# A change to a kernel

A Trainium2 kernel in raw Bass. Each change is traced through the code before it is run; then its result is given, and at the end why.

## The inputs

From the reference program:

~~~python
D_MODEL = 1024
BATCH = 1
SEQ = 256
DEPTH = 1
PLE_DIM = 256
N_DIFF_HEADS = 8
DIFF_HEAD_DIM = 64
DIFF_V_DIM = 2 * DIFF_HEAD_DIM
N_RET_HEADS = 4
RET_KEY_DIM = 128
RET_VAL_DIM = 2 * RET_KEY_DIM
D_FF = 4 * D_MODEL
Q_BLOCK = 128
RET_CHUNK = 128
EPS = 1e-6
DIFF_QK_W = N_DIFF_HEADS * 2 * DIFF_HEAD_DIM
DIFF_V_W = N_DIFF_HEADS * DIFF_V_DIM
RET_QK_W = N_RET_HEADS * RET_KEY_DIM
RET_V_W = N_RET_HEADS * RET_VAL_DIM
IN_SPLITS = (DIFF_QK_W, DIFF_QK_W, DIFF_V_W,
             RET_QK_W, RET_QK_W, RET_V_W, RET_V_W,
             D_MODEL, D_MODEL)
D_IN = sum(IN_SPLITS)
D_MIX = D_MODEL
MLA_HEADS = 8
MLA_NOPE = 64
MLA_ROPE = 32
MLA_V = 64
MLA_Q_RANK = 384
MLA_KV_RANK = 256
ROPE_BASE = 10000.0
MOBA_HEADS = 8
MOBA_HEAD_DIM = 64
MOBA_BLOCK = 256
MOBA_TOPK = 3
D_FF_2 = 2816
FFN_RES = 0.5
NEG_INF = -1e30
IN_SPLITS_2 = (MLA_Q_RANK, MLA_KV_RANK, MLA_ROPE,
             MOBA_HEADS * MOBA_HEAD_DIM, MOBA_HEADS * MOBA_HEAD_DIM, MOBA_HEADS * MOBA_HEAD_DIM)
def setup_inputs(seed=0):
    out = dict(first_inputs(seed))
    for name, value in second_inputs(seed + 1).items():
        if name != "x":
            out[name + "_2"] = value
    return out
def setup_inputs(seed=0):
    import zlib
    import numpy as np
    out = dict(_drawn_inputs(seed))
    spreads = {}
    factors = {'g_mix': 2.747,
     'lam_k1': 4.012,
     'lam_q2': 4.191,
     'g_diff_sub': 6.138,
     'g_ret_sub': 8.0,
     'g_mlp': 3.106,
     'g_ple': 200.0,
     'ffn1_norm_2': 6.52,
     'mix_norm_2': 6.453,
     'mla_q_norm_2': 8.0,
     'mla_kv_norm_2': 8.0,
     'ffn2_norm_2': 7.572,
     'final_norm_2': 20.45}
    for name, (base, spread) in spreads.items():
        noise = np.random.default_rng([zlib.crc32(name.encode()), seed]).standard_normal(out[name].shape)
        drawn = base * np.exp(spread * noise) if base else spread * noise
        out[name] = __import__('jax').numpy.asarray(drawn.astype(out[name].dtype))
    for name, factor in factors.items():
        out[name] = (out[name] * factor).astype(out[name].dtype)
    return out
~~~

## The kernel

This version passes the check below. Parts that the changes do not touch are left out, as marked.

~~~python
import math
from contextlib import ExitStack
import numpy as np
import concourse.bass as bass
from concourse import mybir
P = 128
D, TB, SEQ = 1024, 2, 256
KT = D // P
EPS = 1e-6
BIG = 1e30
RAW_SLOTS, HI_SLOTS = 6, 4
UNIT = 2048
# ... lines 13 to 22 left out
SUB = 256
# ... lines 24 to 36 left out
       (QR + KVR + ROPE + 1024, 512)]
O2_ROWS = (2, 3, 0, 1)
CB_IN2, CB_UQ, CB_UKV = IN_CB, IN_CB + len(IN2), IN_CB + len(IN2) + 2
ACC = {name: n for n, name in enumerate(["bd", "br", "out", "ff", "pg", "f1", "o2", "f2"])}
NORMS = ["mix", "mlp", "ple", "mid", "ffn1", "mix2", "ffn2", "final"]
NORM_X = {"mlp": "out", "ple": "ff", "mid": "pg", "mix2": "f1", "ffn2": "o2", "final": "f2"}
SQ = {item: n for n, item in enumerate(
    [(name, tb) for name in NORMS[:3] for tb in range(TB)]
    + [(name, tb) for tb in range(TB) for name in ("mid", "ffn1")]
    + [(name, tb) for name in NORMS[5:] for tb in range(TB)])}
def unit_width(u):
    if U0["in2"] <= u < U0["in2"] + 2:
        return 4 * QR
    if U0["in2"] + 2 <= u < U0["in2"] + 4:
        return 4 * (KVR + ROPE)
    if U0["uq"] <= u < U0["ukv"]:
        return 3 * QR
    return UNIT
def work_batches():
    order = [("mix", 0, 0), ("mix", 1, 0), ("mix", 0, 1), ("mix", 1, 1)]
    for k in range(IN_CB):
        if 6 <= k < 14:
            order += [("v", k - 6)]
        if k == IN_CB - 1:
            order += [("ya", 0, 0)]
        if 12 <= k:
            order += [("rv", k - 12)]
    order += [("ya", 0, 1)]
    order += [("ya", 1, h) for h in range(2)]
    order += [("yr", tb, h) for tb in range(TB) for h in range(2)]
    order += [("m", tb, h) for tb in range(TB) for h in range(2)]
    order += [("mlp", tb, h) for tb in range(TB) for h in range(2)]
    order += [("p",)]
    order += [("ff", 0, tb) for tb in range(TB)]
    order += [("ple", tb, h) for tb in range(TB) for h in range(2)]
# ... lines 72 to 78 stand in the diff
            order += [(kind + "v", j)]
    order += [("ffn2", tb, h) for tb in range(TB) for h in range(2)]
    order += [("f2", i, tb) for i in (0, FF2 // SUB - 1) for tb in range(TB)]
    return {name: n for n, name in enumerate(order)}
def score_maps():
    order = [("d", 0, 0), ("d", 0, 1)]
    for k in range(6, IN_CB):
        if k - 5 < DH:
            order += [("d", k - 5, 0), ("d", k - 5, 1)]
        if 11 <= k < 15:
            order += [("r", k - 11)]
    order += [("b", h) for h in range(BH)] + [("l", h) for h in range(MH)]
    return {name: n for n, name in enumerate(order)}
WB, SM = work_batches(), score_maps()
SRC = {name: 4 * n for n, name in enumerate(["ya", "m", "final"])}
GAIN = {"c": 32, "final": 48}
X_SUM = {"mlp": "out", "ple": "ff", "ffn1": "pg", "mix2": "f1", "ffn2": "o2"}
X_HALF = {name: TB * n for n, name in enumerate(X_SUM)}
COLUMN = {"mix": 0, "mlp": 32, "ple": 40, "ffn1": 48, "mid": 56, "mix2": 64, "ffn2": 72, "yr": 80}
BLOCKS = 4
SOFT = {("d", h, c): 2 * h + c for h in range(DH) for c in range(2)}
SOFT.update({("b", h): 2 * DH + h for h in range(BH)})
SOFT.update({("l", h): 2 * DH + BH + h for h in range(MH)})
SPLIT, LOW, _n, _m = {}, {}, 0, 0
for _name in WB:
    if _name[0] in COLUMN:
        SPLIT[_name], LOW[_name] = _n, _m
        _n, _m = _n + BLOCKS, _m + BLOCKS - 1
    elif _name[0] in ("p", "ya", "m", "ff", "f1", "f2", "cq", "ckv"):
        SPLIT[_name] = _n
        _n += 1
TURNED = {"f1": 0, "f2": FF2 // SUB - 2}
BY_VEC = (0, 1, 2, 3, 6, 7)
POOL_LOW = (1, 2, 3, 4, 6, 7, 8, 9, 10, 11, 12, 13)
def copies(cb):
# ... lines 114 to 116 left out
def two_blocks(nc, x_d, p_d, g_mix, w_in, lam_q1, lam_k1, lam_q2, lam_k2, g_diff, g_ret, w_bd, w_br, w_out,
# ... lines 118 to 150 left out
    hA_both = sb("hA", [P, KT, 2, SEQ], f32r)
    hA = [hA_both[:, :, s, :] for s in range(2)]
    hB = [sb(f"hB_{s}", [P, KT, SEQ], f32r) for s in ("hi", "lo")]
# ... lines 154 to 161 left out
    vjunk = sb("vjunk", [P, P], bf16)
    rjunk = sb("rjunk", [P, RV], bf16)
    rsm = sb("rsm", [P, 32, TB])
    arena = -(-at[0] // 512) * 512
    def lay(start, *parts):
        out = []
        for name, shape, *dt in parts:
            out.append(sb(name, shape, dt[0] if dt else f32, start))
            start += -(-4 * int(np.prod(shape[1:])) // 32) * 32
        assert start <= nc.sbuf_usable_end, (name, start)
        return out
    qaT, kaT, va, qrT, krT, vr, gr, ga, yr, sT0, sT1 = lay(
        arena, ("qaT", [P, DH, SEQ]), ("kaT", [P, DH, SEQ]), ("va", [P, TB, D]), ("qrT", [P, RH, SEQ]),
        ("krT", [P, RH, SEQ]), ("vr", [P, TB, D]), ("gr", [P, TB, D]), ("ga", [P, TB, D]),
        ("yr", [P, TB, D]), ("sT0", [P, 384]), ("sT1", [P, 384]))
    (gg,) = lay(arena, ("gg", [P, TB, D]))
    qk_tm = lay(named["yr"], ("qk_tm0", [P, TB, HALF]), ("qk_tm1", [P, TB, HALF]))
    lam_v, lam_w = lay(named["ga"], ("lam_v", [P, 4, DHD]), ("lam_w", [P, 2, DHD]))
    L, aT0, aT1, bias0, bias1 = lay(named["hB_hi"], ("L", [P, 4, 384]), ("aT0", [P, 384]), ("aT1", [P, 384]),
                                    ("bias0", [P, 384]), ("bias1", [P, 384]))
    decay0, decay1 = lay(named["bias1"] + 4 * 384, ("decay0", [P, 384]), ("decay1", [P, 384]))
    aT, bias, decay, sT = [aT0, aT1], [bias0, bias1], [decay0, decay1], [sT0, sT1]
    fT0, fT1, act_r, act_f, pl_s, sg, pT0, pT1, p_sb, gain_mid, fE0, fE1 = lay(
        arena, ("fT_hi", [P, 4, SEQ], f32r), ("fT_lo", [P, 4, SEQ], f32r), ("act_r", [P, TB, HALF]),
        ("act_f", [P, TB, HALF]), ("pl_s", [P, TB, D]), ("sg", [P, TB, D]),
        ("pT_hi", [P, 2, SEQ], f32r), ("pT_lo", [P, 2, SEQ], f32r), ("p_sb", [P, TB, 256]), ("gain_mid", [P, D]),
        ("fE_hi", [P, 4, SEQ], f32r), ("fE_lo", [P, 4, SEQ], f32r))
    fT, pT, fE = [fT0, fT1], [pT0, pT1], [fE0, fE1]
    act_T, relu_T = lay(named["fE_lo"] + 16 * SEQ, ("act_T", [P, 2, SEQ]), ("relu_T", [P, 4, SEQ]))
    (mix_t,) = lay(named["va"], ("mix_t", [P, TB, D]))
    (mq_tm, mk_tm, mv, mqT, mkT, cq, ckv, q_tm, k_tm, v_tm, qT, kT, pos_k, posdist, kr) = lay(
        arena, ("mq_tm", [P, TB, 512]), ("mk_tm", [P, TB, 512]), ("mv", [P, TB, 512]), ("mqT", [P, 4, SEQ]),
        ("mkT", [P, 4, SEQ]), ("cq", [P, TB, QR]), ("ckv", [P, TB, KVR + ROPE]),
        ("q_tm", [P, TB, MH, MQ]), ("k_tm", [P, TB, MH, MQ]), ("v_tm", [P, TB, MH, MV]),
        ("qT", [MQ, MH, SEQ]), ("kT", [MQ, MH, SEQ]), ("pos_k", [P, SEQ]), ("posdist", [P, 384]),
# ... lines 197 to 202 stand in the diff
                                  ("ang", [P, TB, 16]), ("turns_", [P, TB, 16]))
    pos_ki, pos_qi, pos_q, freq = lay(named["turns_"] + 4 * TB * 16, ("pos_ki", [P, SEQ], i32), ("pos_qi", [P, TB], i32),
                                      ("pos_q", [P, TB]), ("freq", [P, 16]))
    (xg,) = lay(named["qT"], ("xg", [P, TB, D]))
    ctx = ExitStack()
    bank = [ctx.enter_context(nc.psum_tensor(f"bank{i}", [P, HALF], f32)) for i in range(8)]
    acc = lambda tb, c: bank[2 * tb + c]
    proj = lambda cb, tb: bank[2 * (cb % 2) + tb]
    up = lambda tb, i=1: bank[4 + tb if i else tb]
    score = lambda name: bank[4 + SM[name] % 2]
    work = lambda name: bank[6 + WB[name] % 2]
    first_bank = lambda n: bank[6][:, n * P:(n + 1) * P] if n < 2 else bank[3][:, (n - 2) * P:(n - 1) * P]
    last_sum = lambda c0: bank[6] if c0 > HALF else acc(1, c0 // HALF)
    sems = {}
    def sem(name):
        sems[name] = ctx.enter_context(nc.semaphore(name))
        return sems[name]
    raw_in = [sem(f"raw_in{s}") for s in range(RAW_SLOTS)]
    first_in = [sem(f"first_in{n}") for n in range(6)]
    zeros_ready = sem("zeros_ready")
    first_hi, first_lo, first_turned = sem("first_hi"), sem("first_lo"), sem("first_turned")
    nhalf_ready, act_warm = sem("nhalf_ready"), sem("act_warm")
    hi_ready = sem("hi_ready")
    lo_ready = sem("lo_ready")
    unit_used = sem("unit_used")
    x_in = [sem(f"x_in{n}") for n in range(4)]
    p_in, ident_in, mask_in, lam_in, gd_in = (sem(n) for n in ("p_in", "ident_in", "mask_in", "lam_in", "gd_in"))
    gain_in, mid_in = sem("gain_in"), sem("mid_in")
    g_in = [sem(f"g_in{n}") for n in range(3)]
    g_zero, g_turned, g_ready = sem("g_zero"), sem("g_turned"), sem("g_ready")
    half_sum, norm_lo = sem("half_sum"), sem("norm_lo")
    rs2_ready = sem("rs2_ready")
    decay_in, pos_in = [sem("decay_in0"), sem("decay_in1")], sem("pos_in")
    square_sum = sem("square_sum")
    rstd_ready = sem("rstd_ready")
    mid_ready = sem("mid_ready")
    src_ready = sem("src_ready")
    work_done = sem("work_done")
    work_out = [sem("work_out0"), sem("work_out1")]
    split_hi = sem("split_hi")
    proj_done, proj_out = sem("proj_done"), sem("proj_out")
    qk_turned = sem("qk_turned")
    acc_done, acc_out = sem("acc_done"), sem("acc_out")
    relu_turned, f_hi, f_ready = sem("relu_turned"), sem("f_hi"), sem("f_ready")
    act_turned, turned_hi, turned_lo = sem("act_turned"), sem("turned_hi"), sem("turned_lo")
    up_done, act_ready, up_out = sem("up_done"), sem("act_ready"), sem("up_out")
    score_done, score_out = sem("score_done"), sem("score_out")
    bias_ready = sem("bias_ready")
    exp_ready = sem("exp_ready")
    ysq, rsq = sem("ysq"), sem("rsq")
    ystd, rstd_r, cstd = sem("ystd"), sem("rstd_r"), sem("cstd")
    gates_ready = sem("gates_ready")
    yr_src = sem("yr_src")
    lam_prod, lam_exp = sem("lam_prod"), sem("lam_exp")
    pl_done, pl_out, pg_sig = sem("pl_done"), sem("pl_out"), sem("pg_sig")
    csq, c_src = sem("csq"), sem("c_src")
    pos_ready, ang_ready, trig_ready = sem("pos_ready"), sem("ang_ready"), sem("trig_ready")
    rot_ready, kr_ready = sem("rot_ready"), sem("kr_ready")
    heads_done = sem("heads_done")
# ... lines 262 to 268 stand in the diff
    x_gain, mean_part, mean_ready, scaled = (sem(n) for n in ("x_gain", "mean_part", "mean_ready", "scaled"))
    out_done = sem("out_done")
    def unit_view(buf, n, cols):
        return buf[:, 0:n * cols].rearrange("p (t n) -> p t n", n=cols)
    block = ctx.enter_context(nc.Block())
    @block.sync
    def _(sp):
        def load(u, pieces, turns=0):
            if u >= RAW_SLOTS:
                sp.wait_ge(unit_used, u - RAW_SLOTS + 1 + 12 * turns)
            for dst, w in pieces:
                sp.dma_start(dst, w).then_inc(raw_in[u % RAW_SLOTS], 16)
        def narrow(u, w, kt0, n, c0, cols, turns=0):
            view = unit_view(raw[u % RAW_SLOTS], n, cols)
            h = -(-n // 2)
            load(u, [(view[:, a:b, :], w[(kt0 + a) * P:(kt0 + b) * P, bass.ds(c0, cols)]
                      .rearrange("(t p) n -> p t n", p=P)) for a, b in ((0, h), (h, n))], turns)
        def wide(u, w, row0, turns=0):
            view = unit_view(raw[u % RAW_SLOTS], 2, D)
            load(u, [(view[:, j, :], w[bass.ds(row0 + j * P, P), :]) for j in range(2)], turns)
        def gate_up(u, w_g, w_u, kt0, c0, turns=0):
            view = unit_view(raw[u % RAW_SLOTS], 4, 2 * SUB)
            load(u, [(view[:, :, s * SUB:(s + 1) * SUB], w[kt0 * P:(kt0 + 4) * P, bass.ds(c0, SUB)]
                      .rearrange("(t p) n -> p t n", p=P)) for s, w in enumerate((w_g, w_u))], turns)
        def load_x(tb, c):
            cols = slice(c * HALF, (c + 1) * HALF)
            sp.dma_start(x[:, tb, cols], x_d[tb * P:(tb + 1) * P, cols]).then_inc(x_in[2 * tb + c], 16)
        def load_piece(n):
            u, t, k = (0, n, 1) if n < 4 else (1, 2 * (n - 4), 2)
            view = unit_view(raw[u], 4, HALF)[:, t:t + k, :]
            row = (4 * u + t) * P
            sp.dma_start(view, w_in[row:row + k * P, 0:HALF].rearrange("(t p) n -> p t n", p=P)).then_inc(first_in[n], 16)
        load_x(0, 0)
        load_piece(0)
        load_piece(1)
        load_x(1, 0)
# ... lines 305 to 362 left out
    def rows_of(name):
        kind, b = name[0], work(name)
        if kind == "p":
            return [t[:, :, :] for t in pT], b[:, :].rearrange("p (k t) -> p k t", t=SEQ)
        if kind == "ckv":
            return [t[:, 3:5, :] for t in cT], b[:, :].rearrange("p (k t) -> p k t", t=SEQ)
        if kind in ("ff", "f1", "f2"):
            tb, k0, n, pair = name[2], 0 if kind == "ff" else 2 * (name[1] % 2), 4 if kind == "ff" else 2, fT
        elif kind == "cq":
            tb, k0, n, pair = name[1], 0, 3, cT
# ... lines 373 to 383 left out
    def _(pe):
# ... lines 385 to 390 left out
        def products(outs, h, kt0, n, tb, u, cols, first, last, du=0, t0=0, operand=None):
# ... lines 392 to 408 left out
        def turn(name, blocks, dw=0):
            work_free(WB[name], dw)
            col = 0
            for blk in blocks:
                rows, cols = blk.shape[0], blk.shape[-1]
                mm = pe.transpose(work(name)[0:cols, col:col + rows], blk, ident)
                col += rows
            mm.then_inc(work_done, 1)
        def turned(name, dw=0):
            n = WB[name]
            pe.wait_ge(work_out[n % 2], n // 2 + 1 + dw)
        def block_ready(name, n):
            if n < BLOCKS - 1:
                pe.wait_ge(norm_lo, LOW[name] + n + 1)
            else:
                turned(name)
        def turn_rows(name, buf, tb, halves=range(2)):
            for h in halves:
# ... lines 427 to 432 left out
                turn((name, tb, h), [buf[:, tb, (4 * h + j) * P:(4 * h + j + 1) * P] for j in range(4)])
        def src_turn(name, tb):
            turn_rows(name, x if name in X_SUM else src, tb)
        def narrow_block(out, name, u, tb, cols, middle=None):
# ... lines 437 to 443 left out
        def scores(name, q, k, h):
# ... lines 445 to 448 left out
            pe.matmul(b[:, P:384], q[:, h, P:SEQ], k[:, h, :], start=True, stop=True).then_inc(score_done, 1)
# ... lines 450 to 463 left out
        def ret_scores(h):
# ... lines 465 to 468 left out
            pe.matmul(b[:, 0:SEQ], krT[:, h, 0:P], qrT[:, h, :], start=True, stop=True)
            pe.matmul(b[:, SEQ:384], krT[:, h, P:SEQ], qrT[:, h, P:SEQ], start=True, stop=True)\
# ... lines 471 to 475 left out
        def mix_turn(tb, half):
            pe.wait_ge(x_in[2 * tb + half], 16)
            turn(("mix", tb, half), [x[:, tb, (4 * half + j) * P:(4 * half + j + 1) * P] for j in range(4)])
# ... lines 479 to 561 left out
        def square_product(name, h, u0, operand, before=None, steps=()):
            steps = dict(steps)
            for tb in range(TB):
                acc_free(name, tb)
                for j in range(4):
                    if j % 2 == 0 and operand not in COLUMN:
                        turned((operand, tb, j // 2))
# ... lines 569 to 595 left out
        def ff_turn(name, i, done, cols, di=0, blocks=range(TB)):
            for tb in blocks:
                pe.wait_ge(up_out, done - 1 + tb + 2 * di)
                turn((name, i, tb), [act_f[:, tb, j * P:(j + 1) * P] for j in range(cols // P)], di)
# ... lines 600 to 613 left out
        turn(("p",), [p_sb[:, tb, k * P:(k + 1) * P] for k in range(2) for tb in range(TB)])
# ... lines 615 to 626 left out
        def relu_wide(i):
            u = U0["ff"] + 2 + 4 * (i - 1)
            for j in range(2):
                pe.wait_ge(lo_ready, u + j + 1)
                for f in range(4):
# ... lines 632 to 639 left out
                    for t in range(4):
                        at, kt = t * HALF + f * P, 4 * j + t
                        lo = w_lo[(u + j) % RAW_SLOTS][:, at:at + P]
                        mm = pe.matmul(out[:, 0:SEQ], lo, hA[0][:, kt, :], start=False, stop=(j, t) == (1, 3),
# ... lines 644 to 647 left out
        def relu_down(i, tb, j):
            if i == 0:
                turned(("ff", 0, tb))
# ... lines 651 to 666 left out
        def ple_product(tb):
            if tb:
                pe.wait_ge(pl_out, 1)
            turned(("p",))
# ... lines 671 to 673 left out
        for tb in range(TB):
# ... lines 675 to 685 left out
        def gated(name, norm, base):
            u, n = U0[name], FF2 // SUB
            ff_up0(u, norm)
            def down(v, i, tb, r=0, first=False, last=False):
                if i in (0, n - 1):
                    turned((name, i, tb))
# ... lines 692 to 719 left out
            else:
                pe.wait_ge(turned_lo, TURNED[name] + i - 1)
                turned((name, i, 1))
                pe.wait_ge(lo_ready, v + 4)
                for c0, c1 in LAST:
                    out = last_sum(c0)[:, 0:c1 - c0]
                    for w, k0 in ((v + 2, 2 * ((i - 1) % 2)), (v + 3, 2 * (i % 2))):
                        for t in range(2):
                            todo = product([out], fT, k0 + t, 1, w, t * D + c0)
                            for m, (o, a, b) in enumerate(todo):
                                mm = pe.matmul(o, a, b, start=c0 > HALF and (w, t, m) == (v + 2, 0, 0),
                                               stop=(w, t, m) == (v + 3, 1, 2))
                    mm.then_inc(last_half, 1)
        gated("f1", "ffn1", DFF // HALF)
        def head_scores(kind, h):
            if kind == "b":
                half = slice(h % 2 * BD, h % 2 * BD + BD)
                scores(("b", h), mqT[half], mkT[half], h // 2)
            else:
                scores(("l", h), qT, kT, h)
        def pair(kind, j, beside, between=None):
            if between:
                between()
            else:
                for h in (2 * j + 2, 2 * j + 3):
                    head_scores(kind, h)
            for h in (2 * j, 2 * j + 1):
                m = SOFT[kind, h]
                pe.wait_ge(a_ready, m - 2 * DH + 1)
                turn((kind + "a", h), [L[:, m % 4, b * P:(b + 1) * P] for b in range(3)])
            beside()
            name = (kind + "v", j)
            b = work(name)
            work_free(WB[name])
            for h in (2 * j, 2 * j + 1):
                turned((kind + "a", h))
                v = [mv[:, tb, h * BD:(h + 1) * BD] if kind == "b" else v_tm[:, tb, h, :] for tb in range(TB)]
                a, y = aT[h % 2], b[h % 2 * BD:(h % 2 + 1) * BD]
# ... lines 758 to 770 stand in the diff
                pe.wait_ge(proj_out, copies(cb - 1))
            if n == 0:
                pe.wait_ge(acc_out, 2 * ACC["f1"] + 1)
                narrow_block(proj(cb, 0)[:, :], "mix2", u, 0, cols, lambda: src_turn("mix2", 1))\
                    .then_inc(proj_done, 1)
                pe.wait_ge(acc_out, 2 * ACC["f1"] + 2)
                narrow_block(proj(cb, 1)[:, :], "mix2", u, 1, cols)
            else:
                for j in range(2):
                    for tb in range(TB):
                        mm = products([proj(cb, tb)[:, 0:cols]], hA, 4 * j, 4, tb, u + j, cols, j == 0, j == 1)
                        if j and tb == 0:
                            mm.then_inc(proj_done, 1)
                        if tb:
                            mm.then_inc(unit_used, 1)
                        if (n, j, tb) in between:
                            between[n, j, tb]()
        def queries(n):
# ... lines 789 to 795 stand in the diff
            pe.wait_ge(proj_out, copies(CB_UKV))
            turned(("ckv",))
            mm = products([acc(tb, c)[:, :] for c in range(2)], [t[:, 3:5, :] for t in cT], 0, 2, tb, U0["ukv"], D,
                          True, True)
            mm.then_inc(unit_used if tb else proj_done, 1)
        def turn_heads(buf, pairs=range(MH // 2)):
            for j in pairs:
                for n, (h, tb) in enumerate((h, tb) for h in (2 * j, 2 * j + 1) for tb in range(TB)):
                    mm = pe.transpose(bank[j][0:MQ, n * P:(n + 1) * P], buf[:, tb, h, :], ident)
                mm.then_inc(heads_done, 1)
        def turn_queries():
            pe.wait_ge(rot_ready, 2)
            pe.wait_ge(proj_out, copies(CB_UKV) + 2)
            turn_heads(q_tm)
        def turn_keys():
            pe.wait_ge(k_full, 1)
            for copied in heads_out:
                pe.wait_ge(copied, 1)
            turn_heads(k_tm, (0, 1))
        def turn_keys_rest():
            for copied in heads_out:
                pe.wait_ge(copied, MH // 4)
            turn_heads(k_tm, (2, 3))
        def output(n, tb, t0=0, t1=2):
            if n == 0:
                pe.wait_ge(proj_out, copies(CB_UKV) + 1 + tb)
            pe.wait_ge(cat_ready, n + 1)
            return products([acc(tb, c)[:, :] for c in range(2)], hA, 2 * O2_ROWS[n], t1, tb, U0["o2"] + n, D,
                            n == 0, n == 3 and t1 == 2, t0=t0)
        def output_step(n, tb):
            mm = output(n, tb)
            if tb:
                mm.then_inc(unit_used, 1)
        pe.wait_ge(m_turned, 2)
        for h in range(2):
            head_scores("b", h)
# ... lines 832 to 855 left out
    def _(act):
        def loads(u):
            return 32 * (u // RAW_SLOTS + (u % RAW_SLOTS > 1))
        def hi(u, turns=0):
# ... lines 860 to 865 left out
            act.activation(w_hi[u % HI_SLOTS][:, 0:w], raw[u % RAW_SLOTS][:, 0:w], ACT.Copy).then_inc(hi_ready, 1)
        def split(name, di=0):
            act.wait_ge(work_done, WB[name] + 1 + 2 * di)
            (dst, _), b = rows_of(name)
            if name[0] not in COLUMN:
                act.activation(dst, b, ACT.Copy).then_inc(split_hi, 1)
                return
            c0 = COLUMN[name[0]] + BLOCKS * name[2]
            act.wait_ge(g_ready, 1 if name[0] == "mix" else 2)
            for n in range(BLOCKS):
                act.activation(dst[:, n, :], b[:, n, :], ACT.Copy, scale=g_col[:, c0 + n:c0 + n + 1]).then_inc(split_hi, 1)
        def split_rows(name, tb):
            for h in range(2):
                split((name, tb, h))
# ... lines 880 to 900 left out
        def proj_copy(cb):
# ... lines 902 to 906 left out
            for tb in range(TB):
                proj_ready(cb, tb, U0["in"] + 2 * cb + 1)
                f = ACT.Sigmoid if cb > 12 else ACT.Copy
# ... lines 910 to 917 left out
        def weights_copy(name, h):
            n = WB[name, h]
            act.wait_ge(work_done, n + 1)
            act.activation(aT[h % 2][:, :], work((name, h))[:, 0:384], ACT.Copy).then_inc(work_out[n % 2], 1)
        def diff_y(h):
            n = WB["v", h]
            act.wait_ge(work_done, n + 1)
            for tb in range(TB):
                y = act.activation(src[:, tb, h * P:(h + 1) * P], work(("v", h))[:, tb * P:(tb + 1) * P], ACT.Copy,
                                   scale=rsm[:, 2 * h, tb:tb + 1])
            y.then_inc(work_out[n % 2], 1)
        def ret_y(h):
            n = WB["rv", h]
            act.wait_ge(work_done, n + 1)
            act.activation(yr[:, :, h * RV:(h + 1) * RV], work(("rv", h))[:, :].rearrange("p (t n) -> p t n", n=RV),
                           ACT.Copy).then_inc(work_out[n % 2], 1)
# ... lines 934 to 939 left out
        def first_piece(n):
            act.wait_ge(first_in[n], 16)
            u, cols = (0, slice(n * HALF, (n + 1) * HALF)) if n < 4 else (1, slice((n - 4) * 2 * HALF, (n - 3) * 2 * HALF))
            act.activation(w_hi[u][:, cols], raw[u][:, cols], ACT.Copy).then_inc(hi_ready if n in (3, 5) else first_hi, 1)
        def first_split(n):
# ... lines 945 to 949 left out
            for k in (n, n + 1):
                act.activation(hA[0][:, k, 0:P], first_bank(k), ACT.Copy, scale=g_col[:, k:k + 1]).then_inc(split_hi, 1)
# ... lines 952 to 957 left out
        split(("mix", 1, 0))
        first_piece(4)
        split(("mix", 0, 1))
        first_piece(5)
        split(("mix", 1, 1))
# ... lines 963 to 965 left out
        for k in range(IN_CB + 1):
# ... lines 967 to 971 left out
            if k == IN_CB:
                split(("ya", 0, 0))
# ... lines 974 to 981 left out
            if k == IN_CB:
                split(("ya", 0, 1))
# ... lines 984 to 1011 left out
        def step_ready(i, tb, last_unit, di=0, du=0):
# ... lines 1013 to 1016 left out
        def relu(i, tb, r=0):
            step_ready(i, tb, U0["ff"] + 1 + (4 * i - 2 if i else 0), 3 * r, 12 * r)
            act.activation(act_r[:, tb, :], up(tb, i)[:, :], ACT.Relu).then_inc(act_ready, 1)
        def wide_low(i, b):
            step_ready(i, b, U0["ff"] + 4 * i - 1)
            for f in range(2):
                r = act.activation(act_r[:, b, f * SEQ:(f + 1) * SEQ], bank[4 + 2 * b + f][:, SEQ:2 * SEQ], ACT.Copy)
            r.then_inc(act_ready, 1)
        def relu_split(i):
            act.wait_ge(relu_turned, i)
            act.activation((fT, fE)[i % 2][0][:, :, :], relu_T[:, :, :], ACT.Copy).then_inc(f_hi, 1)
        def tall_split(i):
            for b in range(2):
                act.wait_ge(up_out, 2 * i + b + 1)
                act.activation((fT, fE)[i % 2][0][:, 2 * b:2 * b + 2, :],
                               act_f[:, b, :].rearrange("p (k t) -> p k t", t=SEQ), ACT.Copy).then_inc(f_hi, 1)
# ... lines 1033 to 1035 left out
        split(("p",))
        for i in range(1, DFF // HALF):
            v = U0["ff"] + 2 + 4 * (i - 1)
            hi(v + 3)
            if i == 1:
                for tb in range(TB):
                    split(("ff", 0, tb))
# ... lines 1043 to 1052 left out
        def ple_copy(tb):
# ... lines 1054 to 1057 left out
            for c in range(2):
                s = act.activation(pl_s[:, tb, c * HALF:(c + 1) * HALF], bank[4 + c][:, :], ACT.Copy)
# ... lines 1060 to 1091 left out
        def gated(name, norm, base):
# ... lines 1093 to 1097 left out
            def turned_split(i, r=0):
                act.wait_ge(act_turned, TURNED[name] + i + 4 * r)
                act.activation(fT[0][:, 2 * (i % 2):2 * (i % 2) + 2, :], act_T[:, :, :], ACT.Copy).then_inc(turned_hi, 1)
# ... lines 1101 to 1103 left out
            def step(i, r=0):
                v = u + 2 + 3 * (i - 1)
                hi(v + 3, r)
                if i == 1:
                    for tb in range(TB):
                        split((name, 0, tb))
# ... lines 1110 to 1123 left out
            split((name, i, 0))
            hi(v + 4)
            silu(i, 1)
            split((name, i, 1))
            hi(v + 5)
        gated("f1", "ffn1", DFF // HALF)
        def in2_copy(n):
            buf, cols = [(cq, QR), (ckv, KVR + ROPE), (mq_tm, 512), (mk_tm, 512), (mv, 512)][n]
            for tb in range(TB):
                proj_ready(CB_IN2 + n, tb, U0["in2"] + 2 * n + 1)
                act.activation(buf[:, tb, :], proj(CB_IN2 + n, tb)[:, 0:cols], ACT.Copy, scale=inv_rms("mix2", tb))\
                   .then_inc(proj_out, 1)
        def cat_split(n):
            b = WB[("l" if n < 2 else "b") + "v", 2 * (n % 2) + 1]
            for k in (b - 3, b):
                act.wait_ge(work_out[k % 2], k // 2 + 1)
            act.activation(hA[0][:, 2 * n:2 * n + 2, :], yT[:, 2 * n:2 * n + 2, :], ACT.Copy).then_inc(cat_hi, 1)
        def pair(kind, j, last):
            weights_copy(kind + "a", 2 * j)
            if not last:
                for h in (2 * j + 2, 2 * j + 3):
                    exps(SOFT[kind, h], SM[kind, h])
        squares("mix2", 0)
        split_rows("mix2", 0)
        hi(U0["in2"] + 2)
        squares("mix2", 1)
        split_rows("mix2", 1)
        hi(U0["in2"] + 3)
        for n in range(1, 5):
            in2_copy(n - 1)
            hi(U0["in2"] + 2 + 2 * n)
            if n == 1:
                act.wait_ge(ang_ready, 1)
                act.activation(sin2[:, :, 16:32], sin2[:, :, 16:32], ACT.Sin).then_inc(trig_ready, 1)
                act.activation(cos2[:, :, 0:16], cos2[:, :, 0:16], ACT.Sin).then_inc(trig_ready, 1)
            if n == 2:
                act.wait_ge(proj_out, copies(CB_IN2 + 2))
                for tb in range(TB):
                    for m, (buf, cols) in enumerate(((cq, QR), (ckv, KVR))):
                        if tb or m:
                            act.wait_ge(csq, 2 * tb + m)
                        k = 2 * m + tb
# ... lines 1166 to 1173 stand in the diff
        act.wait_ge(cstd, 1)
        def queries_copy():
            for tb in range(TB):
                proj_ready(CB_UQ, tb, U0["uq"])
                act.activation(q_tm[:, tb, 0:4, :], proj(CB_UQ, tb)[:, 0:QR].rearrange("p (h c) -> p h c", c=MQ), ACT.Copy,
                               scale=rsc[:, tb:tb + 1]).then_inc(proj_out, 1)
        def keys_values_copy(tb):
            proj_ready(CB_UKV, tb, U0["ukv"])
            scale = rsc[:, 2 + tb:3 + tb]
            for c in range(2):
                heads = acc(tb, c)[:, :].rearrange("p (h c) -> p h c", c=NOPE + MV)
                act.activation(k_tm[:, tb, 4 * c:4 * c + 4, 0:NOPE], heads[:, :, 0:NOPE], ACT.Copy, scale=scale)
                kv = act.activation(v_tm[:, tb, 4 * c:4 * c + 4, :], heads[:, :, NOPE:NOPE + MV], ACT.Copy, scale=scale)
            kv.then_inc(proj_out, 1)
        def heads_copy(first, buf):
            for j in (1, 3):
                act.wait_ge(heads_done, first + j + 1)
                act.activation(buf[:, 2 * j:2 * j + 2, :], bank[j][0:MQ, :].rearrange("p (h t) -> p h t", t=SEQ),
                               ACT.Copy).then_inc(heads_out[1], 1)
        for h in range(2):
            exps(SOFT["b", h], SM["b", h])
        queries_copy()
        hi(U0["o2"])
        pair("b", 0, False)
        hi(U0["o2"] + 1)
        keys_values_copy(0)
        pair("b", 1, False)
        keys_values_copy(1)
        act.wait_ge(kr_ready, 1)
        for tb in range(TB):
            k = act.activation(k_tm[:, tb, :, NOPE:MQ], kr[:, tb, :].unsqueeze(1).to_broadcast([P, MH, ROPE]), ACT.Copy)
        k.then_inc(k_full, 1)
        pair("b", 2, False)
        heads_copy(0, qT)
        cat_split(2)
# ... lines 1209 to 1238 left out
        act.activation(src[:, 0, :], xg[:, 0, :], ACT.Copy, scale=inv_rms("final", 0)).then_inc(scaled, 1)
# ... lines 1240 to 1243 left out
        act.activation(src[:, 1, CUT:D], xg[:, 1, CUT:D], ACT.Copy, scale=inv_rms("final", 1)).then_inc(scaled, 1)
# ... lines 1245 to 1247 left out
    def _(vec):
# ... lines 1249 to 1253 left out
        def lo(u, du=0):
# ... lines 1255 to 1258 left out
            vec.tensor_tensor(w_lo[u % RAW_SLOTS][:, 0:w], raw[u % RAW_SLOTS][:, 0:w],
                              w_hi[u % HI_SLOTS][:, 0:w].bitcast(f32), ALU.subtract).then_inc(lo_ready, 1)
        def lo_half(u, n):
            vec.wait_ge(hi_ready, u + 1)
            c = slice(n * UNIT // 2, (n + 1) * UNIT // 2)
            t = vec.tensor_tensor(w_lo[u % RAW_SLOTS][:, c], raw[u % RAW_SLOTS][:, c],
                                  w_hi[u % HI_SLOTS][:, c].bitcast(f32), ALU.subtract)
            if n:
                t.then_inc(lo_ready, 1)
        def split(name, di=0):
            if name[0] in COLUMN:
                low_blocks(name, range(BLOCKS))
                return
            (hi, dst), b = rows_of(name)
            vec.wait_ge(split_hi, SPLIT[name] + 1 + 2 * di)
            vec.tensor_tensor(dst, b, hi.bitcast(f32), ALU.subtract).then_inc(work_out[WB[name] % 2], 1)
        def low_blocks(name, blocks):
# ... lines 1276 to 1278 left out
            for n in blocks:
                vec.scalar_tensor_tensor(out=dst[:, n, :], in0=b[:, n, :], scalar=g_col[:, c0 + n:c0 + n + 1],
                                         in1=hi[:, n, :].bitcast(f32), op0=ALU.mult, op1=ALU.subtract)\
                   .then_inc(norm_lo if n < BLOCKS - 1 else work_out[WB[name] % 2], 1)
        def split_rows(name, tb):
            for h in range(2):
                split((name, tb, h))
# ... lines 1286 to 1303 left out
        def qk_turn(cb, quarters):
            vec.wait_ge(proj_out, copies(cb + 1))
            dst, b0 = {0: (qaT, 0), 1: (qaT, 4), 2: (kaT, 0), 3: (kaT, 4), 6: (qrT, 0), 7: (krT, 0)}[cb]
            whole = qk_tm[cb % 2][:, :, :].rearrange("p t (b j f) -> p t b j f", j=4, f=32)
            there = dst[:, b0:b0 + 4, :].rearrange("p b (t a c) -> p t b a c", a=4, c=32)
            for a in quarters:
                for j in range(4):
                    t = vec.transpose(there[32 * j:32 * j + 32, :, :, a, :], whole[32 * a:32 * a + 32, :, :, j, :])
# ... lines 1312 to 1328 left out
        def weights_turn(h):
            if h >= 2:
                vec.wait_ge(work_done, WB["v", h - 2] + 1)
            whole = L[:, (2 * h + 1) % 4, :].rearrange("p (b j f) -> p b j f", j=4, f=32)
            there = aT[h % 2][:, :].rearrange("p (b a c) -> p b a c", a=4, c=32)
            for a in range(4):
                for j in range(4):
                    t = vec.transpose(there[32 * j:32 * j + 32, :, a, :], whole[32 * a:32 * a + 32, :, j, :])
# ... lines 1337 to 1348 left out
        def first_piece(n):
# ... lines 1350 to 1354 left out
            vec.tensor_tensor(w_lo[u][:, cols], raw[u][:, cols], w_hi[u][:, cols].bitcast(f32), ALU.subtract)\
# ... lines 1356 to 1361 left out
        def first_low(n):
            vec.wait_ge(split_hi, n + 2)
            for k in (n, n + 1):
                vec.scalar_tensor_tensor(out=hA[1][:, k, 0:P], in0=first_bank(k), scalar=g_col[:, k:k + 1],
                                         in1=hA[0][:, k, 0:P].bitcast(f32), op0=ALU.mult, op1=ALU.subtract)\
# ... lines 1367 to 1374 left out
        split(("mix", 1, 0))
        first_piece(4)
        split(("mix", 0, 1))
        first_piece(5)
        split(("mix", 1, 1))
        lo(2)
        for k in range(IN_CB):
# ... lines 1382 to 1411 left out
            if step == 5:
                vec.wait_ge(lam_exp, 1)
                link(vec.tensor_tensor(lam_s[:, 0:1], lam_s[:, 3:4], lam_s[:, 2:3], ALU.subtract))
# ... lines 1415 to 1420 left out
            if k == 15:
# ... lines 1422 to 1430 left out
                split(("ya", 0, 0))
            if k not in POOL_LOW:
                lo(2 * k + 4)
        split(("ya", 0, 1))
# ... lines 1435 to 1440 left out
        for tb in range(TB):
# ... lines 1442 to 1484 left out
        def square(i, tb, r=0):
# ... lines 1486 to 1491 left out
        split(("p",))
        def relu_turn(i):
            vec.wait_ge(up_out, 2 * i + 2)
            whole = act_f[:, :, :].rearrange("p t (k j f) -> p t k j f", j=4, f=32)
            there = relu_T[:, :, :].rearrange("p k (t a c) -> p t k a c", a=4, c=32)
            for a in range(4):
                for j in range(4):
                    t = vec.transpose(there[32 * j:32 * j + 32, :, :, a, :], whole[32 * a:32 * a + 32, :, :, j, :])
            t.then_inc(relu_turned, 1)
        def relu_low(i):
            vec.wait_ge(f_hi, i)
            hi, dst = (t[:, :, :] for t in (fT, fE)[i % 2])
            vec.tensor_tensor(dst, relu_T[:, :, :], hi.bitcast(f32), ALU.subtract).then_inc(f_ready, 1)
        def wide_square(i, b):
            vec.wait_ge(act_ready, 2 * i + b + 1)
            for f in range(2):
                c = slice(f * SEQ, (f + 1) * SEQ)
                s = vec.tensor_tensor(act_r[:, b, c], bank[4 + 2 * b + f][:, 0:SEQ], act_r[:, b, c], ALU.add)
# ... lines 1510 to 1512 left out
        def tall_split(i):
            for b in range(2):
                vec.wait_ge(f_hi, i + b)
                hi, dst = (t[:, 2 * b:2 * b + 2, :] for t in (fT, fE)[i % 2])
                vec.tensor_tensor(dst, act_f[:, b, :].rearrange("p (k t) -> p k t", t=SEQ), hi.bitcast(f32), ALU.subtract)\
                   .then_inc(f_ready, 1)
        for i in range(1, DFF // HALF):
            v = U0["ff"] + 2 + 4 * (i - 1)
            lo(v + 3)
            if i == 1:
                for tb in range(TB):
                    split(("ff", 0, tb))
# ... lines 1525 to 1570 left out
        def gated(name, norm_in, base, norm_out):
# ... lines 1572 to 1577 left out
            def turn_act(i, r=0):
                vec.wait_ge(up_out, 2 * (base + i) + 2 + 8 * r)
                whole = act_f[:, :, 0:SUB].rearrange("p t (k j f) -> p t k j f", j=4, f=32)
                there = act_T[:, :, :].rearrange("p k (t a c) -> p t k a c", a=4, c=32)
                for a in range(4):
                    for j in range(4):
                        t = vec.transpose(there[32 * j:32 * j + 32, :, :, a, :], whole[32 * a:32 * a + 32, :, :, j, :])
                t.then_inc(act_turned, 1)
            def turned_low(i, r=0):
                vec.wait_ge(turned_hi, TURNED[name] + i + 4 * r)
                hi, dst = (t[:, 2 * (i % 2):2 * (i % 2) + 2, :] for t in fT)
                vec.tensor_tensor(dst, act_T[:, :, :], hi.bitcast(f32), ALU.subtract).then_inc(turned_lo, 1)
# ... lines 1590 to 1592 left out
            def step(i, r=0):
# ... lines 1594 to 1597 left out
                if i == 1:
                    for tb in range(TB):
                        split((name, 0, tb))
# ... lines 1601 to 1615 left out
            split((name, i, 0))
            lo(v + 4)
            multiply(i, 1)
            split((name, i, 1))
# ... lines 1620 to 1666 left out
        def positions():
# ... lines 1668 to 1670 left out
            vec.tensor_scalar(posdist[:, 0:P], pos_k[:, 0:P], pos_q[:, 0:1], None, ALU.subtract)
            link(vec.tensor_scalar(posdist[:, P:384], pos_k[:, :], pos_q[:, 1:2], None, ALU.subtract))
# ... lines 1673 to 1713 left out
        def pair_y(kind, j):
            n = WB[kind + "v", j]
            vec.wait_ge(work_done, n + 1)
            vec.tensor_copy(yT[:, j + (4 if kind == "b" else 0), :], work((kind + "v", j))[:, 0:SEQ])\
               .then_inc(work_out[n % 2], 1)
        def cat_split(n):
            vec.wait_ge(cat_hi, O2_ROWS.index(n) + 1)
            vec.tensor_tensor(hA[1][:, 2 * n:2 * n + 2, :], yT[:, 2 * n:2 * n + 2, :],
                              hA[0][:, 2 * n:2 * n + 2, :].bitcast(f32), ALU.subtract).then_inc(cat_ready, 1)
        def pair(kind, j, last):
            if not last:
                next_pair(kind, j + 1)
            n = WB[kind + "a", 2 * j + 1]
            vec.wait_ge(work_done, n + 1)
            vec.tensor_copy(aT[1][:, :], work((kind + "a", 2 * j + 1))[:, 0:384]).then_inc(work_out[n % 2], 1)
        def heads_copy(first, buf, pairs=(0, 2)):
            for j in pairs:
                vec.wait_ge(heads_done, first + j + 1)
                vec.tensor_copy(buf[:, 2 * j:2 * j + 2, :], bank[j][0:MQ, :].rearrange("p (h t) -> p h t", t=SEQ))\
                   .then_inc(heads_out[0], 1)
        def heads_turn(n, buf, dst, quarters=range(4)):
            vec.wait_ge(proj_out, copies(CB_IN2 + n + 1))
            whole = buf[:, :, :].rearrange("p t (b j f) -> p t b j f", j=4, f=32)
            there = dst[:, :, :].rearrange("p b (t a c) -> p t b a c", a=4, c=32)
            for a in quarters:
                for j in range(4):
                    t = vec.transpose(there[32 * j:32 * j + 32, :, :, a, :], whole[32 * a:32 * a + 32, :, :, j, :])
            if quarters[-1] == 3:
                t.then_inc(m_turned, 1)
        lo(U0["in2"] + 3)
        positions()
        lo(U0["in2"] + 4)
        trig_pairs()
        lo(U0["in2"] + 5)
        vec.wait_ge(csq, 4)
        vec.wait_ge(gain_in, GAIN["c"])
        for tb in range(TB):
            for n, (buf, c0, cols) in enumerate(((cq, 0, QR), (ckv, QR, KVR))):
                vec.tensor_tensor(buf[:, tb, 0:cols], buf[:, tb, 0:cols], gain[:, c0:c0 + cols], ALU.mult)\
                   .then_inc(c_src, 1)
        lo(U0["in2"] + 6)
        rotate(vec, link, ckv[:, :, KVR:KVR + ROPE], kr[:, :, :], rope_t[:, :, :], cos2[:, :, :], sin2[:, :, :])\
# ... lines 1756 to 1764 stand in the diff
        lo(U0["uq"])
        lo(U0["uq"] + 1)
        next_pair("b", 0)
        lo(U0["ukv"])
        normalize_pair("b", 0)
        vec.wait_ge(cstd, 1)
        vec.wait_ge(proj_out, copies(CB_UQ + 1))
        for tb in range(TB):
            if tb == 0:
                vec.wait_ge(proj_done, CB_UQ + 2)
            else:
                vec.wait_ge(unit_used, U0["uq"] + 2)
            vec.tensor_scalar(q_tm[:, tb, 4:8, :], proj(CB_UQ + 1, tb)[:, 0:QR].rearrange("p (h c) -> p h c", c=MQ),
                              rsc[:, tb:tb + 1], None, ALU.mult).then_inc(proj_out, 1)
        pair("b", 0, False)
        lo_half(U0["o2"], 0)
        normalize_pair("b", 1)
        pair_y("b", 0)
        pair("b", 1, False)
        lo_half(U0["o2"], 1)
        normalize_pair("b", 2)
        pair_y("b", 1)
        pair("b", 2, False)
        heads_copy(0, qT, (0,))
        normalize_pair("b", 3)
        pair_y("b", 2)
        heads_copy(0, qT, (2,))
        cat_split(2)
        heads_copy(MH // 2, kT, (0,))
        pair("b", 3, True)
        heads_copy(MH // 2, kT, (2,))
        pair_y("b", 3)
        next_pair("l", 0)
        cat_split(3)
        normalize_pair("l", 0)
# ... lines 1800 to 1827 left out
    def _(pool):
# ... lines 1829 to 1847 left out
        def low(u):
# ... lines 1849 to 1851 left out
            pool.tensor_tensor(w_lo[u % RAW_SLOTS][:, 0:w], raw[u % RAW_SLOTS][:, 0:w],
                               w_hi[u % HI_SLOTS][:, 0:w].bitcast(f32), ALU.subtract).then_inc(lo_ready, 1)
# ... lines 1854 to 1897 left out
        for tb in range(TB):
# ... lines 1899 to 1902 left out
        for tb in range(TB):
# ... lines 1904 to 1936 left out
        pool.wait_ge(c_src, 4)
# ... lines 1938 to 1950 left out
def _constants():
    t = np.arange(SEQ)
    dist = t[:, None] - t[None, :]
    causal = lambda m: np.concatenate([m[0:P, 0:P], m[P:SEQ, :]], 1)
# ... lines 1955 to 1959 left out
    for h in range(RH):
        m = np.where(dist >= 0, np.exp(log_gamma[h] * dist), 0.0).T * RK ** -0.5
        decay.append(np.concatenate([m[0:P, :], m[P:SEQ, P:SEQ]], 1))
# ... lines 1963 to 1965 left out
def kernel(**inputs):
# ... lines 1967 to 1978 left out
    out = nc.dram_tensor("out", (SEQ, D), mybir.dt.float32, kind="ExternalOutput").ap()
# ... lines 1980 to 1982 left out
    return r.results[0]["out"].reshape(1, SEQ, D)
~~~

## The check

Each version is built for the chip and then run in the instruction-level simulator with its race detector on. The run must end, and the outputs must be finite and agree with the reference within bounds. A version can fail by a data race, a semaphore race, a deadlock, NaN or inf, wrong values, a read of memory that it has not written, or a refusal by the build. The simulator fills memory that was never written with NaN and refuses most reads of bytes that still belong to an earlier tile. The race detector takes semaphore waits and drains, with what follows from them, as order. Queue order serves between TensorE's matmuls and transposes, except in the row-tile case below; on another engine it does not order a compute instruction's write after an earlier compute instruction's read, whatever the distance. It also counts as data races, when nothing orders them, two engines on one PSUM bank and 32-partition quadrant, reads included; two matmuls from different row tiles of one tiling mode into one bank and quadrant; and two Pool instructions in which different Q7 cores both read or both write the same 16 partitions, the cores being counted from each operand's start partition. A wait on an engine's compute instruction covers its earlier compute instructions. Most reads of SBUF or PSUM bytes last written under another tensor's name are refused, padding included.

## Change 1, to the kernel above

~~~diff
--- before.py
+++ after.py
@@ -72,7 +72,7 @@
     order += [("ffn1", tb, h) for tb in range(TB) for h in range(2)]
     order += [("f1", i, tb) for i in (0, FF2 // SUB - 1) for tb in range(TB)]
     order += [("mix2", tb, h) for tb in range(TB) for h in range(2)]
-    order += [("cq", 0), ("cq", 1), ("ckv",)]
+    order += [("ckv",)]
     for kind in "bl":
         for j in range(BH // 2):
             order += [(kind + "a", 2 * j), (kind + "a", 2 * j + 1)]
@@ -197,6 +197,7 @@
         ("kr", [P, TB, ROPE]))
     (cT0,), (cT1,) = (lay(named[where], (name, [P, 5, SEQ], f32r)) for where, name in (("qT", "cT_hi"), ("kT", "cT_lo")))
     cT = [cT0, cT1]
+    (cq_T,) = lay(named["decay0"], ("cq_T", [P, 3, SEQ]))
     (yT,) = lay(named["src"], ("yT", [P, KT, SEQ]))
     (rope_t, rot_t) = lay(named["kr"] + 4 * TB * ROPE, ("rope_t", [P, TB, ROPE]), ("rot_t", [P, TB, MH, ROPE]))
     cos2, sin2, ang, turns_ = lay(named["rot_t"] + 4 * TB * MH * ROPE, ("cos2", [P, TB, ROPE]), ("sin2", [P, TB, ROPE]),
@@ -262,7 +263,7 @@
     heads_out = [sem("heads_out0"), sem("heads_out1")]
     k_full = sem("k_full")
     a_turned = sem("a_turned")
-    m_turned = sem("m_turned")
+    m_turned, cq_turned, cq_hi, cq_lo = (sem(n) for n in ("m_turned", "cq_turned", "cq_hi", "cq_lo"))
     a_ready, cat_hi, cat_ready = sem("a_ready"), sem("cat_hi"), sem("cat_ready")
     vec_step, pool_step = sem("vec_step"), sem("pool_step")
     last_half, half_added, half_squared = sem("last_half"), sem("half_added"), sem("half_squared")
@@ -758,13 +759,10 @@
                 pe.matmul(y[:, 0:SEQ], v[0], a[:, 0:SEQ], start=True, stop=False, skip_group_check=True)
                 mm = pe.matmul(y[:, P:SEQ], v[1], a[:, SEQ:384], start=False, stop=True, skip_group_check=True)
             mm.then_inc(work_done, 1)
-        def cq_turn():
+        def ckv_turn():
             pe.wait_ge(c_src, 4)
-            for tb in range(TB):
-                turn(("cq", tb), [cq[:, tb, k * P:(k + 1) * P] for k in range(3)])
-        def ckv_turn():
             turn(("ckv",), [ckv[:, tb, k * P:(k + 1) * P] for k in range(2) for tb in range(TB)])
-        between = {(4, 0, 0): cq_turn, (4, 0, 1): ckv_turn}
+        between = {(4, 0, 1): ckv_turn}
         for n, (_, cols) in enumerate(IN2):
             cb, u = CB_IN2 + n, U0["in2"] + 2 * n
             if n >= 2:
@@ -789,7 +787,7 @@
             cb = CB_UQ + n
             pe.wait_ge(proj_out, copies(cb - 1))
             for tb in range(TB):
-                turned(("cq", tb))
+                pe.wait_ge(cq_lo, 1)
                 mm = products([proj(cb, tb)[:, 0:QR]], cT, 0, 3, tb, U0["uq"] + n, QR, True, True)
                 mm.then_inc(unit_used if tb else proj_done, 1)
         def keys_values(tb):
@@ -1166,8 +1164,8 @@
                         act.activation(junk[:, 0:cols], buf[:, tb, 0:cols], ACT.Square, accum_out=ssc[:, k:k + 1])\
                            .then_inc(csq, 1)
             hi(U0["in2"] + 3 + 2 * n)
-        split(("cq", 0))
-        split(("cq", 1))
+        act.wait_ge(cq_turned, 1)
+        act.activation(cT[0][:, 0:3, :], cq_T[:, :, :], ACT.Copy).then_inc(cq_hi, 1)
         split(("ckv",))
         in2_copy(4)
         hi(U0["ukv"])
@@ -1756,9 +1754,16 @@
             .then_inc(kr_ready, 1)
         lo(U0["in2"] + 7)
         heads_turn(2, mq_tm, mqT)
+        vec.wait_ge(c_src, 4)
+        whole = cq[:, :, :].rearrange("p t (b j f) -> p t b j f", j=4, f=32)
+        there = cq_T[:, :, :].rearrange("p b (t a c) -> p t b a c", a=4, c=32)
+        for a in range(4):
+            for j in range(4):
+                t = vec.transpose(there[32 * j:32 * j + 32, :, :, a, :], whole[32 * a:32 * a + 32, :, :, j, :])
+        t.then_inc(cq_turned, 1)
         heads_turn(3, mk_tm, mkT, range(2))
-        split(("cq", 0))
-        split(("cq", 1))
+        vec.wait_ge(cq_hi, 1)
+        vec.tensor_tensor(cT[1][:, 0:3, :], cq_T[:, :, :], cT[0][:, 0:3, :].bitcast(f32), ALU.subtract).then_inc(cq_lo, 1)
         heads_turn(3, mk_tm, mkT, range(2, 4))
         split(("ckv",))
         vec.wait_ge(lo_ready, U0["uq"])
~~~

### Trace

1. Hunks in order.
   - `work_batches`: `("cq", 0)` and `("cq", 1)` leave; WB, SPLIT and the work banks 6/7 are affected.
   - Layout: `cq_T`, [P, 3, SEQ] f32, at `named["decay0"]`.
   - Semaphores: `cq_turned`, `cq_hi`, `cq_lo` added.
   - TensorE: `cq_turn` removed; its `c_src` wait moves to `ckv_turn`, which stays at `(4, 0, 1)`.
   - `queries`: `turned(("cq", tb))` becomes `pe.wait_ge(cq_lo, 1)`.
   - ScalarE: two splits become one copy of `cq_T` to `cT[0][:, 0:3, :]`.
   - VectorE: 16 transposes of `cq` into `cq_T`, then one subtract into `cT[1][:, 0:3, :]`.

2. Does dropping two batches break a bank or a count? Call the old index of `("cq", 0)` N. `ckv` moves from N+2 to N, and every later batch drops by two, so `bank[6 + WB[name] % 2]` and each `work_out[n % 2]` parity stay. Each printed wait takes its target from WB: `work_done` at n+1, `work_out` at n//2+1. The removed batches gave one `work_done` each and one `work_out` per parity, exactly the shift. `split_hi` loses two increments, and SPLIT, built from WB, loses two places: `SPLIT[_name] = _n` for `ckv` is two lower. LOW counts only COLUMN names. All counts agree.

3. Is bank reuse still ordered? `ckv` (N) now follows `("mix2", 1, 0)` (N-2) in its bank, and `("ba", 0)` (N+1) follows `("mix2", 1, 1)` (N-1). `turn` begins with `work_free(WB[name], dw)`; its body is left out, but it takes the index. The last `work_out` of a mix2 batch comes from VectorE's `low_blocks`, the last reader of that bank. For parity N+1, VectorE's increment for N-1 and ScalarE's for N+1 (`weights_copy`) are separated by the turn of `ba` 0, which waits for the bank first. `ckv` and `("ba", 1)` share parity N, and VectorE increments both. No semaphore race arises.

4. Where does `cq_T` lie? From `hB_hi`: L is 4*384*4 = 6144 bytes, aT0 to 7680, aT1 to 9216, bias0 to 10752, bias1 to 12288, decay0 to 13824, decay1 to 15360. `cq_T` needs 3*256*4 = 3072 bytes, 12288 to 15360: exactly decay0 and decay1. hB is 2*8192 = 16384 bytes, so the range lies in `hB_lo`. L, aT and bias, live in the second block's attention, end at 12288. There is no overlap.

5. Can earlier users of those bytes still be running? The decay tiles serve the retention heads of the first block. `hB_lo` last serves the PLE gate product's operand; mix2 uses hA, as `products([proj(cb, tb)[:, 0:cols]], hA, ...)` shows. Before the transposes, `heads_turn(2, ...)` waits `proj_out` at `copies(CB_IN2 + 3)`. ScalarE posts that after TensorE's in2 products, which stand behind all of f1 in its queue. So TensorE's hB reads, and the VectorE writes they waited for, are ordered. No later operand is written to hB; ScalarE's read of `cq_T` precedes `cq_hi`, and VectorE's own read precedes `cq_lo`, on which TensorE waits in `queries`. Closed.

6. Do the transposes fill all of `cq_T` correctly? QR = 384 with j=4, f=32 gives b=3. Source `whole[32a:32a+32, :, :, j, :]` is [32, 2, 3, 32]; destination `there[32j:32j+32, :, :, a, :]` has SEQ = 2*4*32, also [32, 2, 3, 32]. First trip a=0, j=0: partitions 0-31, columns t*128+0..31 of each b. Middle trip a=2, j=1: source partitions 64-95, features b*128+32..63, to partitions 32-63, columns t*128+64..95. Last trip a=3, j=3: partitions 96-127 to 96-127. So `cq_T[32j+f, b, 128t+32a+c] = cq[32a+c, t, 128b+32j+f]`, a full transpose from 32x32 blocks. The Trainium skill's VectorE page says that this engine transposes only 32x32 blocks; the 16 calls place the blocks, each with one SBUF input, so the two-input quadrant hazard does not apply. The 16 writes cover 4*4 quadrant and column groups, so no `cq_T` byte is read that was last written under an earlier name.

7. Are inputs ordered on the same engine? `cq` is scaled in place by VectorE with `.then_inc(c_src, 1)`, 2*2 = 4 increments. The same VectorE page warns that the pipeline drain does not make a same-engine read after write safe. `vec.wait_ge(c_src, 4)` stands before the transposes, so it closes. The subtract reads `cq_T` after `vec.wait_ge(cq_hi, 1)`, ScalarE posts that after `cq_turned`, and the last transpose's increment covers the earlier fifteen. Closed as well.

8. Are the cT operands right? `cT[0][:, 0:3, :]` is a ScalarE copy into f32r, and `cT[1]` is `cq_T` minus that value. Shapes are [P, 3, 256] throughout, and `products(..., cT, 0, 3, tb, ...)` takes columns by tb as before. The value is the gain-scaled `cq`; the rms factor is applied later by `scale=rsc` and by `tensor_scalar`. `cq_lo` follows `cq_hi`, so one TensorE wait covers both halves. `cT_lo` rows 0 to 2 overlap f1's `act_T`; its ScalarE read precedes `turned_hi`, and VectorE's own read precedes `turned_lo`, which TensorE awaited before in2. `ckv` still writes rows 3 to 5, a disjoint range.

9. Is there a wait cycle? VectorE reaches the transposes after the copy of mq (`in2_copy(2)`, ScalarE trip n=3). ScalarE waits `cq_turned` after trip n=4, which included `in2_copy(3)`. VectorE's `heads_turn(3, ..., range(2))` needs only `in2_copy(3)`, already earlier on ScalarE. Then `cq_hi` needs `cq_turned`, given before. ScalarE's `hi(U0["in2"] + 11)` reuses the `w_hi` slot of unit in2+7, whose low part VectorE makes before `heads_turn(2)`; so TensorE can finish that unit. ScalarE then needs the `ckv` turn, which needs unit in2+8 and `c_src`. VectorE prints no `lo` for in2+8 or in2+9, only `vec.wait_ge(lo_ready, U0["uq"])`; the supplier is left out, but its position relative to the changed lines blocks neither new wait on a printed line. `m_turned` reaches 2 after `cq_lo`. No cycle appears.

10. What went with the removed blocks? The `c_src` wait survives in `ckv_turn`, before TensorE's only remaining read of those scaled buffers. TensorE's wait for the converted cq becomes `cq_lo`. `proj_out` guards on the projection banks remain in `queries`. Each new semaphore is incremented once, by one engine, and awaited at 1. The new `whole`, `there` and `t` at VectorE scope do not alter the printed helpers, which bind their own.

11. Weighing: every count that moved is derived from WB, the space is dead at that time, the transpose is complete and each handoff has a wait. The riskiest new access is the write of `cq_T` over old hB/decay bytes; `heads_turn`'s `vec.wait_ge(proj_out, copies(CB_IN2 + n + 1))` with n=2 closes it. What remains is a left-out line that names a cq batch or uses those bytes. The forecast is a pass.

Verdict before the run: it passes the check (chance of passing: 88 in 100).

### Result

The version passed the check. It also gave the right result on a Trainium2 chip.

## Why change 1 passed

A near version failed with a data race:

~~~text
RaceCondition: Single-core race (core 0)
WRITE(cq_T_156) without proper synchronization with prior op WRITE(bias0_120) which is Pool instruction #83, but this WRITE is only synchronized with Pool instructions through #82.
Prior Instruction I-8998 :  PL TensorScalarPtr wait:S[pos_ready]>=1 out=[dt.float32@bias0_120_set:[[384, 128], [1, 384]]] in=[dt.float32@posdist_152_set:[[384, 128], [1, 384]], 4, 1] op0=AluOpType.mult reverse0=False op1=AluOpType.mult reverse1=False apply_transpose=False is_tensor_scalar_addr=False is_scalar_tensor_tensor=False is_tensor_tensor_scan=False negate_second_output=False  update:S[bias_ready]++1
[cut]
~~~

From that version to this one:

~~~diff
--- before.py
+++ after.py
@@ -198,5 +198,5 @@
     (cT0,), (cT1,) = (lay(named[where], (name, [P, 5, SEQ], f32r)) for where, name in (("qT", "cT_hi"), ("kT", "cT_lo")))
     cT = [cT0, cT1]
-    (cq_T,) = lay(named["hB_lo"], ("cq_T", [P, 3, SEQ]))
+    (cq_T,) = lay(named["decay0"], ("cq_T", [P, 3, SEQ]))
     (yT,) = lay(named["src"], ("yT", [P, KT, SEQ]))
     (rope_t, rot_t) = lay(named["kr"] + 4 * TB * ROPE, ("rope_t", [P, TB, ROPE]), ("rot_t", [P, TB, MH, ROPE]))
~~~

The easiest place to break was the address of `cq_T`. Its transposes run while Pool is already preparing the second block's attention biases.

With `KT` = 8, `hB_lo` starts 8*256*4 = 8192 bytes after `hB_hi`, the two being taken one after the other. From `hB_hi`, `L` ends at 6144, `aT0` at 7680, `aT1` at 9216, `bias0` at 10752, `bias1` at 12288 and `decay1` at 15360. `cq_T` takes 3*256*4 = 3072 bytes.

At `named["hB_lo"]`, in the near version, it spans 8192 to 11264: part of `aT1`, all of `bias0` and the first 512 bytes of `bias1`. The message names the pair: a write of `cq_T_156` against Pool instruction #83 (I-8998), which writes `bias0_120` from `posdist`. The new `cq_T` write is ordered behind Pool only through #82.

`(cq_T,) = lay(named["decay0"], ...)` moves it to 12288 through 15360, exactly the two decay tiles, so it meets neither bias tile. The rule is the message's: overlapping writes on two engines need a semaphore order. The handoffs through `c_src`, `cq_turned`, `cq_hi` and `cq_lo` order the new tile's own reads and writes.

The trace in hindsight. The forecast was right. Step 4 decided it: its sums put the end of `bias1` at 12288, where `cq_T` begins, and say the bias tiles are live in the second block's attention. Step 8's "rows 3 to 5" for `ckv` should read rows 3 and 4, the slice `3:5` of five rows. Step 11 named the old hB and decay bytes as the riskiest access; the near run shows that the boundary with the bias tiles was the tighter one. Step 5's account of the last users of `hB_lo`, and step 9's supplier of the low parts for in2+8 and in2+9, rested on left-out lines. The pass shows no race and no hang there in the simulator; the chip run gave the right result.

To carry over. When a new scratch tile is laid over an old buffer, add up the byte range of every alias in that buffer and check which of them another engine may be writing at that time, here Pool's bias tiles.
